# A change to a kernel

A Trainium2 kernel in raw Bass. Each change is traced through the code before it is run; then its result is given, and at the end why.

## The inputs

From the reference program:

~~~python
D_MODEL = 1024
BATCH = 1
SEQ = 256
DEPTH = 2
N_MIXERS = 2
N_SSM_LAYERS = (DEPTH + 1) // 2
N_ATTN_LAYERS = DEPTH // 2
RMS_EPS = 1e-6
SSM_GROUP = 16
SSM_GROUPS = D_MODEL // SSM_GROUP
SSM_STATE = 64
STEP_MIN = 1e-3
STEP_MAX = 1e-1
ATTN_HEAD_DIM = 64
ATTN_HEADS = D_MODEL // ATTN_HEAD_DIM
DILATED_GROUPS = ((128, 1), (512, 4), (2048, 16))
N_DIL_GROUPS = len(DILATED_GROUPS)
QKV_COLS = N_DIL_GROUPS * 3 * ATTN_HEADS * ATTN_HEAD_DIM
ATTN_BLOCK = 128
ROPE_THETA = 10000.0
PEER_HEADS = 8
PEER_N_KEYS = 128
PEER_N_EXPERTS = PEER_N_KEYS * PEER_N_KEYS
PEER_KEY_DIM = 256
PEER_HALF = PEER_KEY_DIM // 2
PEER_TOPK = 16
PEER_CHUNK = 128
kernel_name = "hybrid_s5_dilated_attn_peer"
_drawn_inputs = setup_inputs
def setup_inputs(seed: int = 0) -> dict:
    key = jax.random.key(seed)
    ks = jax.random.split(key, 20)
    f32 = jnp.float32
    nrm = jax.random.normal
    nA, nB = N_SSM_LAYERS, N_ATTN_LAYERS
    G, P, H = SSM_GROUPS, SSM_STATE, SSM_GROUP
    x = nrm(ks[0], (BATCH, SEQ, D_MODEL), f32)
    norm_mix = 1.0 + 0.02 * nrm(ks[1], (DEPTH, D_MODEL), f32)
    norm_ffn = 1.0 + 0.02 * nrm(ks[2], (DEPTH, D_MODEL), f32)
    norm_final = 1.0 + 0.02 * nrm(ks[3], (D_MODEL,), f32)
    s5_lam_re = -0.5 + 0.01 * nrm(ks[4], (nA, G, P), f32)
    s5_lam_im = jnp.pi * jnp.arange(P, dtype=f32) + 0.01 * nrm(ks[5], (nA, G, P), f32)
    s5_log_step = jax.random.uniform(ks[6], (nA, G), f32,
                                     minval=math.log(STEP_MIN), maxval=math.log(STEP_MAX))
    s5_b_re = nrm(ks[7], (nA, G, P, H), f32) * (2 * H) ** -0.5
    s5_b_im = nrm(ks[8], (nA, G, P, H), f32) * (2 * H) ** -0.5
    s5_c_re = nrm(ks[9], (nA, G, H, P), f32) * (2 * P) ** -0.5
    s5_c_im = nrm(ks[10], (nA, G, H, P), f32) * (2 * P) ** -0.5
    s5_d = nrm(ks[11], (nA, D_MODEL), f32)
    s5_w_glu = nrm(ks[12], (nA, D_MODEL, 2 * D_MODEL), f32) * D_MODEL ** -0.5
    attn_w_qkv = nrm(ks[13], (nB, D_MODEL, QKV_COLS), f32) * D_MODEL ** -0.5
    attn_w_o = nrm(ks[14], (nB, ATTN_HEADS * ATTN_HEAD_DIM, D_MODEL), f32) * (
        ATTN_HEADS * ATTN_HEAD_DIM) ** -0.5
    peer_w_q = nrm(ks[15], (DEPTH, D_MODEL, PEER_HEADS * PEER_KEY_DIM), f32) * D_MODEL ** -0.5
    peer_sub_keys = nrm(ks[16], (DEPTH, PEER_HEADS, 2, PEER_N_KEYS, PEER_HALF), f32) * PEER_HALF ** -0.5
    peer_u = nrm(ks[17], (DEPTH, PEER_N_EXPERTS, D_MODEL), f32) * D_MODEL ** -0.5
    peer_v = nrm(ks[18], (DEPTH, PEER_N_EXPERTS, D_MODEL), f32) * PEER_HEADS ** -0.5
    return {"x": x, "norm_mix": norm_mix, "norm_ffn": norm_ffn, "norm_final": norm_final,
            "s5_lam_re": s5_lam_re, "s5_lam_im": s5_lam_im, "s5_log_step": s5_log_step,
            "s5_b_re": s5_b_re, "s5_b_im": s5_b_im, "s5_c_re": s5_c_re, "s5_c_im": s5_c_im,
            "s5_d": s5_d, "s5_w_glu": s5_w_glu, "attn_w_qkv": attn_w_qkv, "attn_w_o": attn_w_o,
            "peer_w_q": peer_w_q, "peer_sub_keys": peer_sub_keys, "peer_u": peer_u,
            "peer_v": peer_v}
def setup_inputs(seed=0):
    import zlib
    import numpy as np
    out = dict(_drawn_inputs(seed))
    spreads = {}
    factors = {}
    for name, (base, spread) in spreads.items():
        noise = np.random.default_rng([zlib.crc32(name.encode()), seed]).standard_normal(out[name].shape)
        drawn = base * np.exp(spread * noise) if base else spread * noise
        out[name] = __import__('jax').numpy.asarray(drawn.astype(out[name].dtype))
    for name, factor in factors.items():
        out[name] = (out[name] * factor).astype(out[name].dtype)
    return out
~~~

## The kernel

This version passes the check below. Parts that the changes do not touch are left out, as marked.

~~~python
from collections import namedtuple
from contextlib import ExitStack
import numpy as np
import concourse.bass as bass
from concourse import mybir
F32 = mybir.dt.float32
U32 = mybir.dt.uint32
ALU = mybir.AluOpType
ACT = mybir.ActivationFunctionType
AX = mybir.AxisListType
P = 128
D = 1024
# ... lines 13 to 16 left out
GROUPS, STATE, GH = 64, 64, 16
PAIRS = GROUPS // 2
PPT = PAIRS // KT
HEADS, DH = 16, 64
DILATED = ((128, 1), (512, 4), (2048, 16))
NG = len(DILATED)
# ... lines 23 to 35 left out
NH = HEADS // 2
# ... lines 37 to 45 left out
M_AT = (0, NG * P)
M_ALL = NG * P + NG * 2 * P
# ... lines 48 to 55 left out
def build(nc, x, gains, lam, b_in, c_out, d_skip, w_glu, w_qkv, w_o, w_q, keys, experts, consts,
          masks, out):
    ctx = ExitStack()
    with ctx:
        def sb(name, shape, dt=F32):
            return ctx.enter_context(nc.sbuf_tensor(name, shape, dt))
        def sem(name):
            return ctx.enter_context(nc.semaphore(name))
# ... lines 64 to 76 left out
        rows = lay[:, :, 0].bitcast(U32)
        dots = sb("dots", [P, 2, 2])
        gelus = sb("gelus", [P, 2, 2])
        S = sb("S", [P, 2, 2, TG])
# ... lines 81 to 85 left out
        mx = sb("mx", [P, NC * HEADS])
        nmx = sb("nmx", [P, NC * HEADS])
        den = sb("den", [P, NC * HEADS])
        rden = sb("rden", [P, NC * HEADS])
        skip = sb("skip", [P, KT])
        ps = ctx.enter_context(nc.psum_tensor("ps", [P, 8, 512], F32))
# ... lines 92 to 96 left out
        def banks(a, b):
            return ps[:, a:b, :].rearrange("p b n -> p (b n)")
# ... lines 99 to 125 left out
        (lre, lim, step, xr, turn, whole, frac, sn, cs, lbre, lbim, dn, rdn, ta, tb, cre, cim,
# ... lines 127 to 147 left out
        K0 = view(area, 0, NG, 8, P)
        V0 = view(area, 3072, NG, D)
        K1 = view(area, 6144, NG, 4, P)
        V1 = view(area, 7680, NG, BLOCK)
        QT = view(area, 9216, NG, 4, P)
# ... lines 153 to 155 left out
        SS = [view(area, 10752 + 768 * i, 768) for i in range(2)]
        PT = [view(area, 12288 + 768 * i, 768) for i in range(2)]
        mask = view(area, 13824, 2 * NG * P)
# ... lines 159 to 185 left out
        var_ready = sem("var_ready")
        root_ready = sem("root_ready")
        normed = sem("normed")
        turned = sem("turned")
        hT_ready = sem("hT_ready")
        lam_dve = sem("lam_dve")
        lam_act = sem("lam_act")
        tab_dve = sem("tab_dve")
        x_ready = sem("x_ready")
        whole_ready = sem("whole_ready")
        tab_pool = sem("tab_pool")
        mg_ready = sem("mg_ready")
        tab_act = sem("tab_act")
        coef_ready = sem("coef_ready")
        c_ready = sem("c_ready")
        pool_step = sem("pool_step")
        zr_ready = sem("zr_ready")
        zi_ready = sem("zi_ready")
        z0_ready = sem("z0_ready")
        pool_prod = sem("pool_prod")
        ms_ready = sem("ms_ready")
        scanned = sem("scanned")
        cw_ready = sem("cw_ready")
        bu_ready = sem("bu_ready")
        bu_used = sem("bu_used")
        prod_ready = sem("prod_ready")
        y_ready = sem("y_ready")
        y_open = sem("y_open")
        y_base = sem("y_base")
        y_gelu = sem("y_gelu")
        sig_ready = sem("sig_ready")
        glu_done = sem("glu_done")
        q_copied = sem("q_copied")
        first_q = sem("first_q")
        score_done = sem("score_done")
        score_copied = sem("score_copied")
        best_ready = sem("best_ready")
        gate_exp = sem("gate_exp")
        sel_ready = sem("sel_ready")
        idx_ready = sem("idx_ready")
        first_rows = sem("first_rows")
        h_spread = sem("h_spread")
        hrep_ready = sem("hrep_ready")
        landed = [sem(f"landed{i}") for i in range(RING)]
        dots_ready = sem("dots_ready")
        gelu_ready = sem("gelu_ready")
        gated = sem("gated")
        s_ready = sem("s_ready")
        v_pe = sem("v_pe")
        peer_done = sem("peer_done")
        acc_roped = sem("acc_roped")
        acc_v = sem("acc_v")
        roped = sem("roped")
        qk_turned = sem("qk_turned")
        qk_copied = sem("qk_copied")
        s_done = sem("s_done")
        s_masked = sem("s_masked")
        nmx_ready = sem("nmx_ready")
        p_ready = sem("p_ready")
        p_turned = sem("p_turned")
        pT_copied = sem("pT_copied")
        pv_done = sem("pv_done")
        o_scaled = sem("o_scaled")
        o_turned = sem("o_turned")
        oT_ready = sem("oT_ready")
        wo_done = sem("wo_done")
        out_ready = sem("out_ready")
        out_done = sem("out_done")
        block = ctx.enter_context(nc.Block())
        class Gather:
            def __init__(self, slot):
                self.slot, self.done = slot, 0
            def at(self, phase, n):
                if phase is None:
                    return
                end = STEPS * phase + 2 * min(n, PAIRS_G)
# ... lines 262 to 267 stand in the diff
            last_phase = ph == 2 * NC - 1 and (i > 0 or heads[1] > 1)
            return QUARTERS * ph + i + 2 + last_phase
        FIRST = [(0, 0, (h, h + 1)) for h in range(QH)]
        LAST = [(2 * NC - 1, 0, (h, h + 1)) for h in range(QH)]
        BANKS0 = (5, 6, 7, 4)
        PARTS0_AT = (4, 5, 6, 7, 9, 13, 17, 21, 25, 27, 30, 34)
        S5_AT = 10, 14, 19, 23, 28, 32, 37, 41, 46
        ON_POOL = {5: 1, 6: 1}
        ACT_TURNS = 3
        SPREAD_TO = (2, 3, 2, 3, 2, 3, 4, 2)
        SPREAD_BEHIND = (None, None, 0, 1, 2, 3, None, 4)
        TOPK_PARTS = 4
        GLU_AT, NORM1_AT, WQ_AT = 46, 51, 54
        QKV_AT = 3, 27
        PARTS_AT = (1, 3, 4, 5, 7, 8, 9, 10, 11, 13, 14, 15)
# ... lines 283 to 288 stand in the diff
        LAST_PARTS = (None, None, None, None, 5, 7, 9, 11, 14, 17, 20, 23, 25, 28, 31, 34)
        LAST_NORM = 40
        @block.sync
        def _(sp):
            def load_gain(n):
                which = n % 2
                sp.dma_start(gains_at[which][:, :],
                             gains[n:n + 1, :].to_broadcast([P, D])).then_inc(gain_in[which], 16)
            def load_keys(layer):
                sp.dma_start(keysT[:, :, :], keys[layer]).then_inc(keys_in, 16)
            sp.dma_start(small[:, 0:3, :], lam).then_inc(lam_in, 16)
            sp.dma_start(con[:, 0:C_IOTA], consts[:, 0:C_IOTA]).then_inc(ramp_in, 16)
            sp.dma_start(X[:, 0, :], x[0:P, :]).then_inc(x_in[0], 16)
            load_gain(0)
            sp.dma_start(WB.rearrange("p a b c -> p (a b c)"), b_in).then_inc(wb_in, 16)
            sp.dma_start(craw[:, :, :, :], c_out).then_inc(craw_in, 16)
            sp.dma_start(con[:, C_IOTA:C_ALL], consts[:, C_IOTA:C_ALL]).then_inc(con_in, 16)
            sp.dma_start(skip[:, :], d_skip).then_inc(skip_in, 16)
            sp.dma_start(X[:, 1, :], x[P:2 * P, :]).then_inc(x_in[1], 16)
            def weights(layer, c, first, last):
                for i in range(first, last):
                    n = item(layer, c, i)
                    if layer == 0:
                        src = w_glu[i] if i < WQ0 else w_q[0, i - WQ0]
                    elif i < WO:
                        src = w_qkv[i]
                    elif i < WQ1:
                        src = w_o[i - WO]
                    else:
                        src = w_q[1, i - WQ1]
                    if n == 1:
                        sp.wait_ge(glu_used, 2)
                    if n >= 2:
                        sp.wait_ge(w_used, n - 1)
                    sp.dma_start(wt[:, n % 2].rearrange("p k n -> p (k n)"), src).then_inc(w_in[n % 2], 16)
            def next_gain(e, n):
                sp.wait_ge(normed, e + 1)
                load_gain(n)
            for i in range(4):
                sp.dma_start(wglu[i].rearrange("p k n -> p (k n)"), w_glu[i]).then_inc(glu_in[i], 16)
            weights(0, 0, 4, 5)
            load_gain(1)
            load_keys(0)
            weights(0, 0, 5, 6)
            sp.wait_ge(glu_used, 4)
            for i in range(2):
                sp.dma_start(wq_ring[i].rearrange("p k n -> p (k n)"), w_q[0, 2 + i]).then_inc(wq_in[i], 16)
            weights(0, 1, 0, 1)
            next_gain(norm_event(0, 1, 0), 2)
            sp.wait_ge(idx_ready, event(0, QUARTERS - 1))
            weights(0, 1, 1, 8)
            next_gain(norm_event(0, 1, 1), 3)
            for c in range(NC):
                weights(1, c, 0, 8)
# ... lines 343 to 345 left out
                n = NG * P * (c + 1)
                sp.dma_start(mask[:, 0:n], masks[:, M_AT[c]:M_AT[c] + n]).then_inc(mask_in, 16)
# ... lines 348 to 354 left out
        def _(pe):
            def slot(s):
                u, second = divmod(s, 2)
                if not second:
                    return
                phase, at = divmod(s, STEPS)
                n, j = divmod(at, QUAD)
# ... lines 362 to 364 left out
                for half in range(2):
                    for i in range(2):
                        t = j - 1 + i
                        last = pe.matmul(ps[TG * t:TG * (t + 1), half, :], S[:, u % 2, i, :],
                                         ring[:, (2 * u + i) % RING, D + half * 512:D + (half + 1) * 512],
                                         start=(n == 0), stop=(n == QUADS - 1), skip_group_check=True)
                last.then_inc(v_pe, 1)
            g = Gather(slot)
            def spread_block(phase, u, bank, behind):
                j, half = divmod(u, 2)
                rows_j = slice(TG * j, TG * (j + 1))
                if behind is not None:
                    pe.wait_ge(hrep_ready, 2 * QUAD * phase + behind + 1)
                pe.matmul(ps[:, bank, :], rep[rows_j, :], H[rows_j, half * 512:(half + 1) * 512],
                          start=True, stop=True, skip_group_check=True).then_inc(h_spread, 1)
# ... lines 380 to 419 left out
            def project_turned(n, bank, second_half=None, parts=(0, 1, 2, 3), done=None, w=None,
# ... lines 421 to 424 left out
                for k in range(KT):
                    if k == KT // 2 and second_half is not None:
                        pe.wait_ge(hT_ready, second_half + 1)
                    for m in parts:
                        last = pe.matmul(ps[:, bank, m * P:(m + 1) * P], w[:, k, m * P:(m + 1) * P],
                                         hT[:, k, :], start=(opens and k == 0 and m == parts[0]),
                                         stop=(k == KT - 1), skip_group_check=True)
# ... lines 432 to 465 left out
            def score_quarter(ph, i, heads=(0, QH)):
                pe.wait_ge(q_copied, event(ph, i, heads))
                bank = 4 + i + (heads == (1, 2))
                for m in range(2 * heads[0], 2 * heads[1]):
                    last = pe.matmul(ps[:, bank, m * P:(m + 1) * P], qT[:, i % 2, m, :],
                                     keysT[:, QHP * i + m, :], start=True, stop=True,
                                     skip_group_check=True)
# ... lines 473 to 484 left out
            def s5_bu(c, k):
# ... lines 486 to 490 left out
                for r in range(2):
                    for q in range(PPT):
                        quad = slice(32 * q, 32 * (q + 1))
                        last = pe.matmul(ps[:, 4 + q, r * P:(r + 1) * P], WB[quad, k, r, :],
                                         hT[quad, k, :], start=True, stop=True, skip_group_check=True)
# ... lines 496 to 498 left out
            def s5_y(c, k):
# ... lines 500 to 507 left out
                for i, (w, m) in enumerate(((0, p1), (0, p3), (1, p2), (1, p4))):
                    for q in range(PPT):
                        last = pe.matmul(ps[32 * q:32 * (q + 1), 2, 0:P],
                                         CW[:, PPT * k + q, w, :], m[:, q, :],
                                         start=False, stop=(i == 3),
                                         skip_group_check=True)
                last.then_inc(y_ready, 1)
            def glu_first(k):
                pe.wait_ge(y_gelu, k + 1)
                for i in (2, 0, 3, 1):
                    if k == 0:
                        pe.wait_ge(glu_in[i], 16)
                    if i == 1:
                        if k + 1 < KT:
                            pe.wait_ge(y_base, k + 2)
                        last = pe.matmul(ps[:, 2, P:512], gT[:, k, :], wglu[1][:, k, 0:384], start=False,
                                         stop=(k == KT - 1), skip_group_check=True)
                        if k == KT - 1:
                            last = glu_rest(k)
                    else:
                        bank = (3, None, 0, 1)[i]
                        last = pe.matmul(ps[:, bank, :], gT[:, k, :], wglu[i][:, k, :], start=(k == 0),
                                         stop=(k == KT - 1), skip_group_check=True)
                    if k == KT - 1:
                        last.then_inc(glu_used, 1)
            def glu_rest(k):
                return pe.matmul(ps[:, 4, 0:P], gT[:, k, :], wglu[1][:, k, 384:512], start=(k == 0),
                                 stop=(k == KT - 1), skip_group_check=True)
            def first_scores():
# ... lines 537 to 539 left out
                def score(count, bank, i, parts=(0, 1, 2, 3)):
                    pe.wait_ge(q_copied, count)
                    for m in parts:
                        last = pe.matmul(ps[:, bank, m * P:(m + 1) * P], qT[:, i % 2, m, :],
                                         keysT[:, QHP * i + m, :], start=True, stop=True,
                                         skip_group_check=True)
# ... lines 546 to 555 left out
                    pe.wait_ge(wq_in[i - 2], 16)
                    project_turned(None, BANKS0[i], done=wq_used, w=wq_ring[i - 2])
                g.at(0, 1)
                score(3, BANKS0[2], 2)
                score(4, BANKS0[3], 3)
                g.at(0, 2)
                project_turned(item(0, 0, WQ0 + 1), BANKS0[1])
                g.at(0, 3)
                score(5, BANKS0[1], 1)
            def layer0(gphase, c):
                e = norm_event(0, c, 0)
                if c == 0:
                    turn_halves(H, e, 0)
                    pe.wait_ge(half_copied, 1)
                    pe.wait_ge(wb_in, 16)
                else:
                    turn(H, e)
                    g.at(gphase, S5_AT[0])
                    pe.wait_ge(hT_ready, e + 1)
                    pe.wait_ge(best_ready, event(0, 1))
                    pe.wait_ge(score_copied, 1)
                s5_bu(c, 0)
                open_y()
                for k in range(KT):
                    g.at(gphase, S5_AT[k] + (1 if k else 2))
                    if k + 1 < KT:
                        s5_bu(c, k + 1)
                    g.at(gphase, S5_AT[k] + (2 if k else 3))
                    if c == 0 and k == KT - 1:
                        pe.wait_ge(bu_used, KT)
                        for n in range(k - 1):
                            glu_rest(n)
                    if c == 0 and k:
                        glu_first(k - 1)
                    if c == 0 and k == KT - 1:
                        glu_rest(k - 1)
                    s5_y(c, k)
                if c == 0:
                    glu_first(KT - 1)
                    first_scores()
                    return
                for i in range(4):
                    g.at(gphase, GLU_AT + i)
                    if i == 0:
                        pe.wait_ge(y_gelu, KT * (c + 1))
                    project(item(0, c, GLU + i), 4 + i, gT)
                peer_scores(gphase, 0, c, NORM1_AT, WQ_AT)
            def attn_turn(n):
                m = 2 * (n // 3) + n % 3
                pe.wait_ge(roped, m + 1)
                if m >= 2:
                    pe.wait_ge(qk_copied, m - 1)
                for j in range(4):
# ... lines 609 to 622 stand in the diff
                                         skip_group_check=True)
                last.then_inc(s_done, 1)
            def attn_pt(c, half, h):
                u = HEADS * c + NH * half + h
                pe.wait_ge(p_ready, u + 1)
# ... lines 628 to 634 stand in the diff
                u = HEADS * c + NH * half + h
                pe.wait_ge(pT_copied, u + 1)
                if h == 0 and u:
                    pe.wait_ge(o_scaled, 2 * c + half)
                n = NG * (c + 1)
                for j in range(n):
                    gr, kb = divmod(j, c + 1)
                    vv = (V0[:, gr, (NH * half + h) * DH:(NH * half + h + 1) * DH] if kb == 0 else
                          V1[:, gr, h * DH:(h + 1) * DH])
                    last = pe.matmul(ps[:, 7, h * DH:(h + 1) * DH], PT[u % 2][:, j * P:(j + 1) * P], vv,
                                     start=(j == 0), stop=(j == n - 1), skip_group_check=True)
                last.then_inc(pv_done, 1)
            def layer1(gphase, c):
                e = norm_event(1, c, 0)
                g.at(gphase, 1)
                pe.wait_ge(hrep_ready, 2 * QUAD * (gphase + 1))
                turn(H, e)
                for half in range(2):
                    base = QKV_AT[half]
                    for j in range(11):
                        g.at(gphase, base + j)
                        n = 9 * (2 * c + half) + j
                        if j < 9:
                            if j == 0 and half == 0:
                                pe.wait_ge(hT_ready, e + 1)
                            if j == 0 and half == 1:
                                pe.wait_ge(s_masked, HEADS * c + NH)
                            if j >= 2 and j % 3 == 1:
                                pe.wait_ge(acc_v, (n - 2) // 3 + 1)
                            elif j >= 2:
                                pe.wait_ge(acc_roped, 2 * ((n - 2) // 3) + (n - 2) % 3 + 1)
                            project(item(1, c, QKV + 9 * half + j), 2 + j % 2, hT)
                        if j == 2 and half == 0:
                            pe.wait_ge(best_ready, event(c + 1, 1))
                        if j >= 2 and (j - 2) % 3 < 2:
                            attn_turn(n - 2)
                    base = HEADS_AT + HALF_AT * half
                    for i in range(NH + 3):
                        g.at(gphase, base + i)
                        if i == 0:
                            pe.wait_ge(best_ready, event(c + 1, QUARTERS - 1))
                            pe.wait_ge(qk_copied, 6 * (2 * c + half + 1))
                            pe.wait_ge(acc_roped, 6 * (2 * c + half + 1))
                            pe.wait_ge(acc_v, 3 * (2 * c + half + 1))
                        if 2 <= i < NH + 2:
                            attn_pt(c, half, i - 2)
                        if i >= 3:
                            attn_pv(c, half, i - 3)
                        if i < NH:
                            attn_s(c, half, i)
                g.at(gphase, WO_AT)
                pe.wait_ge(o_scaled, 2 * (c + 1))
                for k in range(KT):
# ... lines 688 to 707 left out
        def _(act):
# ... lines 709 to 713 left out
            def slot(s):
                u, second = divmod(s, 2)
                if not second:
                    return
                phase, at = divmod(s, STEPS)
                n, j = divmod(at, QUAD)
# ... lines 720 to 739 left out
            def copy_block(phase, u, bank):
                j, half = divmod(u, 2)
                act.wait_ge(h_spread, 2 * QUAD * phase + u + 1)
                act.copy(hrep(phase, j)[:, half * 512:(half + 1) * 512], ps[:, bank, :]).then_inc(hrep_ready, 1)
# ... lines 744 to 758 left out
            def copy_turn(dst, src_ready, count, done):
                act.wait_ge(src_ready, count)
                act.copy(dst[:, :, :].rearrange("p k t -> p (k t)"), banks(2, 4)).then_inc(done, 1)
            def copy_half(half, event, use):
                if half == 0:
                    act.wait_ge(half_turned, use + 1)
                    act.copy(hT[:, 0:4, :].rearrange("p k t -> p (k t)"), ps[:, 2, :]).then_inc(half_copied, 1)
                else:
                    act.wait_ge(turned, event + 1)
                    act.copy(hT[:, 4:8, :].rearrange("p k t -> p (k t)"), ps[:, 3, :]).then_inc(hT_ready, 1)
# ... lines 769 to 784 left out
            def last_first_gates(gphase, ph, at_wq):
                for h in range(QH):
# ... lines 787 to 791 left out
                    act.copy(qT[:, 0, 2 * h:2 * h + 2].rearrange("p k t -> p (k t)"),
# ... lines 793 to 797 left out
            def copy_query(ph, i, n):
# ... lines 799 to 801 left out
                act.copy(qT[:, i % 2].rearrange("p k t -> p (k t)"),
                         ps[:, 4 + i, :]).then_inc(q_copied, 1)
            def gate_quarter(ph, i, heads=(0, QH), apart=None):
# ... lines 805 to 813 left out
                for j in range(QUAD):
                    for r in range(QUAD):
                        last = act.copy(lay[TG * r:TG * (r + 1), ph % NC, :, j, n:n + width],
                                        sel[TG * j:TG * (j + 1), :, at + width * r:at + width * (r + 1)])
                    if e == 1:
                        link(last)
                        act.copy(rows[:, 0, j, 0:width],
# ... lines 821 to 824 left out
                act.copy(rows[:, ph % NC, :, n:n + width],
# ... lines 826 to 837 left out
            def whole_turns(k):
                q = slice(PPT * k, PPT * (k + 1))
# ... lines 840 to 850 left out
            def spread_mag(k):
                if k >= 2:
                    act.wait_ge(zi_ready, k - 1)
                act.copy(MG[k % 2][:, :, 1:P], mag[:, PPT * k:PPT * (k + 1)].unsqueeze(2).to_broadcast(
                    [P, PPT, P - 1])).then_inc(mg_ready, 1)
            def table(k):
                q = slice(PPT * k, PPT * (k + 1))
# ... lines 858 to 864 left out
            def place_c():
                for w, scale in enumerate((1.0, -1.0)):
                    act.wait_ge(c_ready, w + 1)
                    for a in range(2):
                        half = slice(STATE * a, STATE * (a + 1))
# ... lines 870 to 881 left out
            def spread_step(k):
                if k:
                    act.wait_ge(scanned, k)
                act.copy(MS[:, :, 1:P], mag[:, PPT * k:PPT * (k + 1)].unsqueeze(2).to_broadcast(
                    [P, PPT, P - 1])).then_inc(ms_ready, 1)
            def first_layer0():
# ... lines 888 to 920 left out
                def copy_q(i, bank, parts=slice(0, QHP)):
                    act.copy(qT[:, i % 2, parts].rearrange("p k t -> p (k t)"),
                             ps[:, bank, P * parts.start:P * parts.stop]).then_inc(q_copied, 1)
                act.wait_ge(first_q, 1)
                copy_q(0, 4, slice(0, 2))
                act.wait_ge(z0_ready, KT)
                spread_h()
                gate_quarter(*FIRST[0])
                act.wait_ge(w_used, item(0, 0, WQ0) + 1)
                copy_q(0, BANKS0[0], slice(2, 4))
                gate_quarter(*FIRST[1])
                act.wait_ge(wq_used, 1)
                act.wait_ge(score_done, 2)
                copy_q(2, BANKS0[2])
                g.at(0, 1)
                act.wait_ge(wq_used, 2)
                copy_q(3, BANKS0[3])
                g.at(0, 3)
                act.wait_ge(w_used, item(0, 0, WQ0 + 1) + 1)
                act.wait_ge(score_done, 4)
                copy_q(1, BANKS0[1])
                for i in range(2):
                    last = act.copy(late_scores[i].rearrange("p a n -> p (a n)"), ps[:, BANKS0[2 + i], :])
                last.then_inc(score_copied, 1)
                g.at(0, PARTS0_AT[0])
                copy_turn(hT, turned, norm_event(0, 1, 0) + 1, hT_ready)
                g.at(0, PARTS0_AT[3])
                gate_quarter(0, 1, apart=(0, PARTS0_AT[3] + 1))
            def layer0(gphase, c):
                e = norm_event(0, c, 0)
                link(act.activation(MS[:, :, 0:1], ramp[:, 0:PPT].unsqueeze(2), ACT.Copy, scale=0.0))
                spread_step(0)
                g.at(gphase, S5_AT[0])
                act.wait_ge(hT_ready, e + 1)
                act.wait_ge(y_open, c + 1)
                base_y(c, 0)
                for n in range(S5_AT[0] + 1, S5_AT[KT] + 1):
                    g.at(gphase, n)
                    if n in PARTS0_AT[7::4]:
                        gate_quarter(0, PARTS0_AT.index(n) // TOPK_PARTS + 1, apart=(0, n + 1))
                    if n in S5_AT:
                        k = S5_AT.index(n) - 1
                        if k + 1 < KT:
                            spread_step(k + 1)
                        gelu_y(c, k)
                g.at(gphase, GLU_AT + 4)
                act.wait_ge(w_used, item(0, c, GLU + 4))
                act.activation(sig, banks(6, 8), ACT.Sigmoid).then_inc(sig_ready, 1)
                peer_scores(gphase, 0, c, NORM1_AT, WQ_AT)
            def exp_p(c, half, h):
                u, n = HEADS * c + NH * half + h, NG * P * (c + 1)
                act.wait_ge(nmx_ready, u + 1)
                act.activation(SS[u % 2][:, 0:n], SS[u % 2][:, 0:n], ACT.Exp, bias=nmx[:, u:u + 1],
                               scale=DH ** -0.5, accum_out=den[:, u:u + 1]).then_inc(p_ready, 1)
            def copy_pt(c, half, h):
                u, n = HEADS * c + NH * half + h, NG * P * (c + 1)
# ... lines 977 to 983 stand in the diff
                copy_turn(hT, turned, e + 1, hT_ready)
                for half in range(2):
                    base = QKV_AT[half]
                    for j in range(9 + 3):
                        g.at(gphase, base + j)
                        if half == 0 and base + j in PARTS_AT[3::4]:
                            gate_quarter(c + 1, PARTS_AT.index(base + j) // TOPK_PARTS + 1,
                                         apart=(gphase, base + j + 1))
                        if j >= 1 and j <= 9 and (j - 1) % 3 == 2:
                            act.wait_ge(w_used, item(1, c, QKV + 9 * half + j))
                            gr = (j - 1) // 3
                            dst = V0[:, gr, half * BLOCK:(half + 1) * BLOCK] if c == 0 else V1[:, gr, :]
                            act.copy(dst, ps[:, 2 + (j - 1) % 2, :]).then_inc(acc_v, 1)
                        if j >= 3 and (j - 3) % 3 < 2:
                            gr, k = divmod(j - 3, 3)
                            m = 6 * (2 * c + half) + 2 * gr + k
                            act.wait_ge(qk_turned, m + 1)
                            dst = (QT[:, gr] if k == 0 else
                                   K0[:, gr, 4 * half:4 * half + 4, :] if c == 0 else K1[:, gr])
                            act.copy(dst.rearrange("p m t -> p (m t)"), ps[:, 4 + m % 2, :]).then_inc(qk_copied, 1)
                    base = HEADS_AT + HALF_AT * half
                    if half == 0:
                        g.at(gphase, PARTS_AT[-1])
                        gate_quarter(c + 1, QUARTERS - 1, apart=(gphase, PARTS_AT[-1] + 1))
                    for i in range(1, NH + 3):
                        g.at(gphase, base + i)
                        if i - 1 < NH:
                            exp_p(c, half, i - 1)
                        if i >= 3:
                            copy_pt(c, half, i - 3)
                g.at(gphase, WO_AT + 1)
                copy_turn(gT, o_turned, c + 1, oT_ready)
                peer_scores(gphase, 1, c, WO_AT + 3, WO_AT + 7)
            act.wait_ge(lam_in, 16)
            act.activation(step, small[:, 2, :], ACT.Exp).then_inc(lam_act, 1)
            act.wait_ge(lam_dve, 1)
            act.activation(mag, xr, ACT.Exp).then_inc(lam_act, 1)
            act.wait_ge(lam_dve, 2)
            act.activation(sn, frac, ACT.Sin, scale=TWO_PI).then_inc(lam_act, 1)
            act.wait_ge(zeroed, 6)
            link(act.activation(absf, frac, ACT.Abs))
            act.activation(cs, absf, ACT.Sin, bias=half_pi[:, 0:1], scale=-TWO_PI).then_inc(lam_act, 1)
            root(0)
            first_layer0()
            layer0(0, 1)
            phase_end(0)
            root(norm_event(1, 0, 0))
            layer1(1, 0)
            phase_end(1)
            root(norm_event(1, 1, 0))
            layer1(2, 1)
            phase_end(2)
            last_gates()
# ... lines 1037 to 1039 left out
        def _(pool):
# ... lines 1041 to 1051 left out
            def turns(k):
                q, shape = slice(PPT * k, PPT * (k + 1)), [P, PPT, P]
                pool.tensor_tensor(sinT[:, q, :], spread(ramp, 1, shape), spread(frac[:, q], 2, shape),
                                   ALU.mult).then_inc(x_ready, 1)
            def part_of_turn(k):
                q = slice(PPT * k, PPT * (k + 1))
# ... lines 1058 to 1084 left out
            def last_state(k):
                q, end = slice(PPT * k, PPT * (k + 1)), slice(P - 1, P)
# ... lines 1087 to 1104 left out
            for s in range(2 * NC * STEPS):
                phase, at = divmod(s, STEPS)
                n, j = divmod(at, QUAD)
# ... lines 1108 to 1117 left out
                pool.indirect_dma_start(
                    ring[:, s % RING, :], None, experts[phase // NC],
                    bass.IndirectOffsetOnAxis(ap=rows[:, phase % NC, j, n:n + 1], axis=0)
                ).then_inc(landed[s % RING], 16)
        @block.vector
        def _(v):
# ... lines 1124 to 1128 left out
            def slot(s):
                u, second = divmod(s, 2)
                phase, at = divmod(s, STEPS)
                n, j = divmod(at, QUAD)
                c, b, i = phase % NC, u % 2, s % RING
                if not second:
# ... lines 1135 to 1141 left out
                last = v.tensor_tensor_reduce(ring[:, i, 0:D], ring[:, i, 0:D], hrep(phase, j),
                                              1.0, 0.0, ALU.mult, ALU.add, dots[:, b, second:second + 1])
                if not second:
# ... lines 1145 to 1147 left out
            def peer_end(phase):
# ... lines 1149 to 1153 left out
                v.tensor_tensor(X[:, c, :], X[:, c, :], banks(0, 2), ALU.add).then_inc(peer_done, 1)
# ... lines 1155 to 1172 left out
            def norm_halves(c, e):
# ... lines 1174 to 1180 left out
                for half in range(2):
                    cols = slice(half * 512, (half + 1) * 512)
# ... lines 1183 to 1185 left out
            def s5_lambda():
                v.wait_ge(lam_in, 16)
                v.wait_ge(lam_act, 1)
                v.tensor_tensor(xr, lre, step, ALU.mult).then_inc(lam_dve, 1)
                link(v.tensor_tensor(turn, lim, step, ALU.mult))
# ... lines 1191 to 1194 left out
            def s5_tables():
                v.wait_ge(ramp_in, 16)
                for k in range(1):
                    q = slice(PPT * k, PPT * (k + 1))
# ... lines 1199 to 1295 left out
            def first_layer0():
# ... lines 1297 to 1302 left out
                for half in range(2):
                    cols = slice(half * BLOCK, (half + 1) * BLOCK)
# ... lines 1305 to 1318 left out
            def layer0(gphase, c):
                for n in range(PARTS0_AT[0], S5_AT[KT] + 1):
                    g.at(gphase, n)
                    if n in PARTS0_AT:
                        i, part = divmod(PARTS0_AT.index(n), TOPK_PARTS)
# ... lines 1324 to 1338 left out
                link(v.tensor_tensor(sig, sig, banks(4, 6), ALU.mult))
# ... lines 1340 to 1368 left out
            def sum_pairs(ph, i, heads):
# ... lines 1370 to 1377 left out
                hs = slice(*heads)
                ms = slice(2 * heads[0], 2 * heads[1])
# ... lines 1380 to 1385 left out
            def best_of_sums(ph, i, heads):
                w = top_k_at(ph, i)
                cand2 = w.S2.rearrange("p (h two) n -> p h (two n)", two=2)
                hs = slice(*heads)
# ... lines 1390 to 1405 left out
            def find_experts(ph, i, heads):
                w = top_k_at(ph, i)
                e, nh = event(ph, i, heads), heads[1] - heads[0]
                ihalves = w.itopf.rearrange("p (h two) k -> p h two k", two=2)
                hs, steps = slice(*heads), slice(TOPK * heads[0], TOPK * heads[1])
                v.tensor_scalar(w.posi[:, hs], w.pos[:, hs], 4, None, ALU.logical_shift_right)
                link(v.tensor_scalar(w.posj[:, hs], w.pos[:, hs], TOPK - 1, None, ALU.bitwise_and))
                posf2 = w.posf.rearrange("p (two s) -> p two s", two=2)[:, :, steps]
                link(v.tensor_copy(posf2, w.posij[:, :, steps]))
                n = TOPK * nh
                eq = view(w.eq, 0, 2 * n, TOPK).rearrange("p (two s) k -> p two s k", two=2)
                shape = [P, 2, n, TOPK]
                link(v.tensor_tensor(eq, spread(posf2, 3, shape),
                                     iota.unsqueeze(1).unsqueeze(1).to_broadcast(shape), ALU.is_equal))
                for half in range(2):
                    eq4 = eq[:, half].rearrange("p (h k) i -> p h k i", h=nh)
                    last = v.tensor_tensor(eq4, eq4, spread(ihalves[:, hs, half, :], 2,
                                                            [P, nh, TOPK, TOPK]), ALU.mult)
                link(last)
                link(v.tensor_reduce(w.found[:, :, steps], eq, AX.X, ALU.add))
                if e > 1:
                    v.wait_ge(idx_ready, e - 1)
                v.scalar_tensor_tensor(out=sel[:, 0, steps], in0=w.found[:, 0, steps], scalar=float(NKEYS),
                                       in1=w.found[:, 1, steps], op0=ALU.mult, op1=ALU.add)
                v.wait_ge(gate_exp, e)
                link(v.tensor_reduce(w.gsum[:, hs], w.gex[:, hs], AX.X, ALU.add))
                link(v.reciprocal(w.grec[:, hs], w.gsum[:, hs]))
                v.tensor_tensor(sel[:, 1, steps].rearrange("p (h k) -> p h k", h=nh), w.gex[:, hs],
                                spread(w.grec[:, hs], 2, [P, nh, TOPK]), ALU.mult).then_inc(sel_ready, 1)
            def other_quarters(ph):
                for i in range(1, QUARTERS):
                    for part in range(TOPK_PARTS):
                        g.at(ph, LAST_PARTS[TOPK_PARTS * i + part])
                        top_k_part(ph, i, part)
            def rope(c, half, j):
                n = 9 * (2 * c + half) + j
                m = 2 * (n // 3) + n % 3
                v.wait_ge(w_used, item(1, c, QKV + 9 * half + j) + 1)
                shape = [P, NH, DH]
                acc, ra, rb, rr = [t.rearrange("p (h e) -> p h e", h=NH)
                                   for t in (ps[:, 2 + j % 2, :], RA, RB, RR[m % 2])]
                cos = con[:, C_COS + DH * c:C_COS + DH * (c + 1)]
                sin = con[:, C_SIN + DH * c:C_SIN + DH * (c + 1)]
                if m:
                    v.wait_ge(roped, m)
                v.tensor_tensor(ra, acc, spread(cos, 1, shape), ALU.mult)
                v.tensor_tensor(rb, acc, spread(sin, 1, shape), ALU.mult).then_inc(acc_roped, 1)
                v.wait_ge(acc_roped, m + 1)
                if m >= 2:
                    v.wait_ge(qk_turned, m - 1)
                lo, hi = slice(0, DH // 2), slice(DH // 2, DH)
                v.tensor_tensor(rr[:, :, lo], ra[:, :, lo], rb[:, :, hi], ALU.subtract)
                v.tensor_tensor(rr[:, :, hi], ra[:, :, hi], rb[:, :, lo], ALU.add).then_inc(roped, 1)
            def attn_mask(c, half, h):
                u, n = HEADS * c + NH * half + h, NG * P * (c + 1)
# ... lines 1461 to 1468 stand in the diff
                                ALU.mult).then_inc(nmx_ready, 1)
            def attn_scale(c, half):
                u = HEADS * c + NH * half
                v.wait_ge(pv_done, u + NH)
                v.wait_ge(p_ready, u + NH)
                link(v.reciprocal(rden[:, u:u + NH], den[:, u:u + NH]))
                v.tensor_tensor(O[:, half * BLOCK:(half + 1) * BLOCK].rearrange("p (h e) -> p h e", h=NH),
                                ps[:, 7, :].rearrange("p (h e) -> p h e", h=NH),
                                spread(rden[:, u:u + NH], 2, [P, NH, DH]), ALU.mult).then_inc(o_scaled, 1)
            def layer1(gphase, c):
                norm(gphase, 0, c, norm_event(1, c, 0), normed, h_spread, 2 * QUAD * (2 + c))
                for half in range(2):
                    base = QKV_AT[half]
                    for n in range(1 if half == 0 else base + 1, (PARTS_AT[-1] + 1, base + 11)[half]):
                        g.at(gphase, n)
                        if half == 0 and n in PARTS_AT:
                            i, part = divmod(PARTS_AT.index(n), TOPK_PARTS)
                            top_k_part(gphase, i + 1, part)
                        j = n - base - 2
                        if 0 <= j < 9 and j % 3 < 2:
                            rope(c, half, j)
                    base = HEADS_AT + HALF_AT * half
                    if half == 0:
                        v.wait_ge(mask_in, 16 * (c + 1))
                    for i in range(1, NH + 1):
                        g.at(gphase, base + i)
                        attn_mask(c, half, i - 1)
                    g.at(gphase, base + (NH + 2) + 1)
                    attn_scale(c, half)
                g.at(gphase, WO_AT + 3)
                v.wait_ge(w_used, item(1, c, WO + 2))
                v.tensor_tensor(X[:, c, :], X[:, c, :], banks(4, 6), ALU.add).then_inc(wo_done, 1)
                v.wait_ge(wo_done, c + 1)
                norm(gphase, WO_AT + 3, c, norm_event(1, c, 1), normed, None, 0)
                if c == 0:
                    top_k(gphase, WO_AT + 9, 2 + c, 0)
                    return
                for h in range(QH):
                    for part in range(TOPK_PARTS):
                        g.at(gphase, HEAD_PARTS[h][part])
                        top_k_part(LAST[h][0], 0, part, LAST[h][2])
            s5_lambda()
            s5_tables()
            v.wait_ge(x_in[0], 16)
            norm_halves(0, 0)
            first_layer0()
            norm_scale(1, norm_event(0, 1, 0), normed, h_spread, 2 * QUAD)
            top_k(None, 0, *FIRST[1])
            layer0(0, 1)
            peer_end(0)
            v.wait_ge(peer_done, 1)
            layer1(1, 0)
            peer_end(1)
            v.wait_ge(peer_done, 2)
# ... lines 1523 to 1530 left out
def _constants():
# ... lines 1532 to 1536 left out
    inv = np.float32(10000.0) ** (-np.arange(DH // 2, dtype=np.float32) / np.float32(DH // 2))
    ang = np.arange(SEQ, dtype=np.float32)[:, None] * inv.astype(np.float32)[None, :]
    for c in range(NC):
        a = np.tile(ang[c * P:(c + 1) * P], (1, 2))
        con[:, C_COS + DH * c:C_COS + DH * (c + 1)] = np.cos(a)
        con[:, C_SIN + DH * c:C_SIN + DH * (c + 1)] = np.sin(a)
    masks = np.zeros((P, M_ALL), np.float32)
    for c in range(NC):
        n = P * (c + 1)
        for g, (window, dilation) in enumerate(DILATED):
# ... lines 1547 to 1550 left out
def _layout(i):
# ... lines 1552 to 1554 left out
    step = np.repeat(i["s5_log_step"][0], STATE).reshape(GROUPS, STATE)
    lam = np.stack([by_state(i["s5_lam_re"][0]), by_state(i["s5_lam_im"][0]), by_state(step)], 1)
# ... lines 1557 to 1595 left out
~~~

## The check

Each version is built for the chip and then run in the instruction-level simulator with its race detector on. The run must end, and the outputs must be finite and agree with the reference within bounds. A version can fail by a data race, a semaphore race, a deadlock, NaN or inf, wrong values, a read of memory that it has not written, or a refusal by the build. The simulator fills memory that was never written with NaN and refuses most reads of bytes that still belong to an earlier tile.

## Change 1, to the kernel above

~~~diff
--- before.py
+++ after.py
@@ -262,6 +262,8 @@
                 while self.done < end:
                     self.slot(self.done)
                     self.done += 1
+        def score_at(c, h):
+            return (1024 if c else 512) * (h % 2)
         def event(ph, i, heads=(0, QH)):
             if ph == 0 and i == 0:
                 return heads[1]
@@ -283,6 +285,7 @@
         HEADS_AT = 17
         HALF_AT = 21
         WO_AT = 49
+        HEADS_BY_TWO = (1,)
         HEAD_PARTS = (58, 58, 59, 59), (60, 60, 61, 61)
         HEAD_GATE = 59, 61
         LATE_AT = None, (1, 2, 4), (6, 8, 10), (14, 16, 18)
@@ -609,14 +612,34 @@
                     last = pe.transpose(ps[:, 4 + m % 2, j * P:(j + 1) * P],
                                         RR[m % 2][:, j * P:(j + 1) * P], ident)
                 last.then_inc(qk_turned, 1)
+            def attn_s_two(c, half, h):
+                u = HEADS * c + NH * half + h
+                if h:
+                    pe.wait_ge(s_masked, u)
+                n = NG * (c + 1)
+                for j in range(n):
+                    for second in range(2):
+                        gr, kb = divmod(j, c + 1)
+                        rows = slice(DH * second, DH * (second + 1))
+                        at = score_at(c, h + second) + j * P
+                        kt = K0[rows, gr, 4 * half + h // 2, :] if kb == 0 else K1[rows, gr, h // 2, :]
+                        last = pe.matmul(ps[:, 2 + at // 512, at % 512:at % 512 + P],
+                                         QT[rows, gr, h // 2, :], kt, start=True, stop=True,
+                                         skip_group_check=True)
+                        if j == n - 1:
+                            last.then_inc(s_done, 1)
             def attn_s(c, half, h):
+                if c in HEADS_BY_TWO:
+                    if h % 2 == 0:
+                        attn_s_two(c, half, h)
+                    return
                 u = HEADS * c + NH * half + h
                 rows = slice(DH * (h % 2), DH * (h % 2 + 1))
                 if h >= 2 - c:
                     pe.wait_ge(s_masked, u - 1 + c)
                 for gr in range(NG):
                     for kb in range(c + 1):
-                        at = (1 - c) * 512 * (u % 2) + (gr * (c + 1) + kb) * P
+                        at = score_at(c, h) + (gr * (c + 1) + kb) * P
                         kt = K0[rows, gr, 4 * half + h // 2, :] if kb == 0 else K1[rows, gr, h // 2, :]
                         last = pe.matmul(ps[:, 2 + at // 512, at % 512:at % 512 + P],
                                          QT[rows, gr, h // 2, :], kt, start=True, stop=True,
@@ -628,7 +651,7 @@
                 if u:
                     pe.wait_ge(pT_copied, u)
                 for j in range(NG * (c + 1)):
-                    last = pe.transpose(ps[:, 5 + j // 4, (j % 4) * P:(j % 4 + 1) * P],
+                    last = pe.transpose(ps[:, 5 + (j + 2) // 4, ((j + 2) % 4) * P:((j + 2) % 4 + 1) * P],
                                         SS[u % 2][:, j * P:(j + 1) * P], ident)
                 last.then_inc(p_turned, 1)
             def attn_pv(c, half, h):
@@ -977,7 +1000,7 @@
                 act.wait_ge(p_turned, u + 1)
                 if u >= 2:
                     act.wait_ge(pv_done, u - 1)
-                act.copy(PT[u % 2][:, 0:n], banks(5, 7)[:, 0:n]).then_inc(pT_copied, 1)
+                act.copy(PT[u % 2][:, 0:n], banks(5, 7)[:, 2 * P:2 * P + n]).then_inc(pT_copied, 1)
             def layer1(gphase, c):
                 e = norm_event(1, c, 0)
                 g.at(gphase, 2)
@@ -1461,8 +1484,8 @@
                 v.wait_ge(s_done, u + 1)
                 if u >= 2:
                     v.wait_ge(p_turned, u - 1)
-                at = (1 - c) * 512 * (u % 2)
-                v.tensor_tensor_reduce(SS[u % 2][:, 0:n], banks(2, 4)[:, at:at + n], mask[:, 0:n],
+                at = score_at(c, h)
+                v.tensor_tensor_reduce(SS[u % 2][:, 0:n], banks(2, 6)[:, at:at + n], mask[:, 0:n],
                                        1.0, NEG, ALU.add, ALU.max, mx[:, u:u + 1]).then_inc(s_masked, 1)
                 v.wait_ge(s_masked, u + 1)
                 v.tensor_scalar(nmx[:, u:u + 1], mx[:, u:u + 1], -(DH ** -0.5), None,
~~~

### Trace

1. The hunks in order.
 - `score_at(c, h)` gives 512 columns (c=0) or 1024 columns (c=1) times head parity.
 - `HEADS_BY_TWO = (1,)` selects c=1.
 - `attn_s_two` issues the score matmuls of heads h and h+1 interleaved into `ps` from bank 2 on, and increments `s_done` once per head.
 - `attn_s` calls it for even h and returns at odd h. Its c=0 offset becomes `score_at`.
 - `attn_pt` moves its transposes two 128-column blocks further, in banks 5 and 6.
 - `copy_pt` reads `banks(5, 7)` from column 256.
 - `attn_mask` reads `banks(2, 6)` at `score_at(c, h)`.

2. c=0 addresses. `score_at(0,h)` is 0 or 512. HEADS=16 and NH=8 are even, so h%2 equals u%2 and the offset is the old one. With n=384, heads sit in bank 2 or bank 3. Transposes j=0,1 go to bank 5 columns 256 to 511, and j=2 goes to bank 6 columns 0 to 127. The copy reads 256 to 639 of the pair, exactly those blocks. This part agrees.

3. c=1 addresses. n=768. An even head takes 0 to 767: bank 2 whole, bank 3 columns 0 to 255. An odd head takes 1024 to 1791: bank 4 whole, bank 5 columns 0 to 255. No matmul crosses a bank, since each block is 128 wide at a multiple of 128. Transposes j=0,1 use bank 5 columns 256 to 511, and j=2..5 fill bank 6. The copy reads 256 to 1023 of `banks(5, 7)`. The bytes are disjoint, but bank 5 now has two users.

4. Are values and counts right in `attn_s_two`? `gr, kb = divmod(j, 2)` for j=0..5 gives the same block order as the old `gr * (c + 1) + kb`. Rows 0:64 serve the even head and 64:128 the odd one, with `h // 2` shared. `s_done` rises for head h at j=5, second=0, and for h+1 one matmul later. `attn_mask` waits `s_done >= u + 1`, so each mask waits for its own head. Counts match at h=0, 2 and 6.

5. Is reuse of the score columns protected? At h=2, `pe.wait_ge(s_masked, u)` has u=HEADS*c+8*half+2, meaning heads 0 and 1 are masked. At h=0 of half 1, the projection waited `s_masked, HEADS * c + NH`, and the turns use banks 4 and 5 only after it. At i=0 `qk_copied` reaches 6*(2c+half+1), so banks 4 and 5 are free of turned q and k. The WO stage waits `o_scaled`, which is behind every mask of the pass. Score bytes are protected.

6. Do the interleaved matmuls from different row halves meet in one bank? Second=0 writes banks 2 and 3, second=1 writes banks 4 and 5. The PSUM page warns against different row tiles in the same bank; here they differ. Between successive pairs the masks are waited for. Closed. `start=True` clears bits only, and neither scores nor transposes accumulate, so the shared bank 5 loses no partial sum.

7. Can it deadlock? PE trip i=2 does `attn_pt(0)`, then `attn_s_two(2)` waiting for mask 1. Mask 1 is DVE trip i=2 and needs `s_done` of head 1, issued at PE trip 0. Its SS wait, `p_turned, u - 1`, concerns the previous parity user, already turned. At trip i=4, mask 3 is needed, which needs the turn of head 1 from PE trip 3. At trip i=6, mask 5 needs the turn of head 3 from trip 5. No cycle appears in the printed waits. Several lines of the slot functions are left out.

8. Bank 5, DVE against PE: what orders mask 1 against `attn_pt(0)`? Mask 1 runs on DVE and reads 1024 to 1791 of `banks(2, 6)`, including bank 5 columns 0 to 255. `attn_pt(c, half, 0)` waits `pe.wait_ge(p_ready, u + 1)` and `pe.wait_ge(pT_copied, u)`. `p_ready` for head 0 follows `nmx_ready` for head 0, which DVE raises before it issues mask 1. `pT_copied` concerns earlier heads. Neither wait covers mask 1. The wait that would cover it, `pe.wait_ge(s_masked, u)` in `attn_s_two(2)`, stands after `attn_pt(0)` on PE. So PE may write bank 5 columns 256 to 511 while DVE reads columns 0 to 255 of the same bank and all 128 partitions.

9. Could the gather work order them by accident? DVE does `g.at(gphase, base + 2)` before mask 1, and PE does `g.at(gphase, base + 2)` before `attn_pt(0)`. Both place the two accesses after the same gather step, with no edge from mask 1 to PE. That makes them rather likely to be close in time. The middle trip repeats it: `attn_pt(2)` at i=4 waits `p_ready` of head 2, while mask 3 is DVE trip 4. The last pair, `attn_pt(6)` at i=8 against mask 7, is the same. Disjoint columns do not help: the PSUM page in the Trainium skill says a TensorE write and a VectorE read of one bank and quadrant collide even at different addresses.

10. Bank 5, ACT against PE: `copy_pt(0)` follows `exp_p(2)` on ACT. That waits for mask 2, hence for head 2's last score matmul, but not for head 3's last one (j=5, second=1), which writes bank 5 columns 128 to 255 just after. This window is narrow but also has no semaphore. ACT's `copy_pt(0)` and DVE's mask 3 can both read bank 5 as well, and nothing printed separates them.

11. Before the change, scores stayed in banks 2 and 3 and transposes in 5 and 6, so no mask shared a bank with `attn_pt`. The new sharing is therefore introduced by these hunks. The printed GLU code waits `pe.wait_ge(y_base, k + 2)` before writing other columns of bank 2, which is consistent with keeping engines apart by bank.

12. Weighing. Values, offsets, counts and progress hold. The fault met first is at c=1, half 0: mask 1 reads bank 5 while `attn_pt(0)` writes it, unordered. The narrower ACT windows of step 10 come later. The forecast is a data race in the form of a PSUM bank conflict. The remaining doubt is that the columns are disjoint, so a check by bytes alone would let it through.

Verdict before the run: it fails with a data race (chance of passing: 24 in 100).

### Result

The version failed with a data race.

~~~text
PsumBankConflict: PSUM bank conflict (core 0): PE WRITE(ps) and the earlier DVE READ(ps) both use PSUM bank 5, partitions 0-31, and nothing orders them: the earlier instruction is DVE instruction #1536 and engine PE is only synchronized with DVE instructions through #1535.
Prior Instruction I-11646 : DVE TENSOR_TENSOR_REDUCE_ADD_MAX wait:S[p_turned]>=16 out=[dt.float32@area_set+11520:[[15872, 128], [1, 768]], dt.float32@mx_set+17:[[32, 128], [1, 1]]] in=[dt.float32@ps_set+2048:[[4096, 128], [1, 768]], dt.float32@area_set+13824:[[15872, 128], [1, 768]], -300000000000000000000000000000000000000, 1] isa_opcode=174 verify=True op_name=TENSOR_TENSOR_REDUCE_ADD_MAX rd1_en=True subdim=0 shape=CustomDveShape.TTSS imm2=0.0 row=2 perf_max=0 stateful=False 
Current Instruction I-2691 :  PE Matmult wait:S[pT_copied]>=16 out=[dt.float32@ps_set+2816:[[4096, 128], [1, 128]]] in=[dt.float32@con_set:[[656, 128], [1, 128]], dt.float32@area_set+10752:[[15872, 128], [1, 128]]] start_tensor_calc=True stop_tensor_calc=True is_transpose=True tile_size=(128, 128) tile_position=(0, 0) 
~~~

## Trying a fix

Step 8 found this fault. Instruction #1536 is head 1's mask at c=1: `ps_set+2048` and 768 columns reach bank 5. The current transpose writes `ps_set+2816`, and PE knows DVE only through #1535. `attn_pt` needs that mask; step 10's score-to-`copy_pt` window needs closing too.

~~~diff
--- before.py
+++ after.py
@@ -651,4 +651,6 @@
                 if u:
                     pe.wait_ge(pT_copied, u)
+                if c in HEADS_BY_TWO and h % 2 == 0:
+                    pe.wait_ge(s_masked, u + 2)
                 for j in range(NG * (c + 1)):
                     last = pe.transpose(ps[:, 5 + (j + 2) // 4, ((j + 2) % 4) * P:((j + 2) % 4 + 1) * P],
@@ -1482,5 +1484,5 @@
             def attn_mask(c, half, h):
                 u, n = HEADS * c + NH * half + h, NG * P * (c + 1)
-                v.wait_ge(s_done, u + 1)
+                v.wait_ge(s_done, u + (2 if c in HEADS_BY_TWO and h % 2 == 0 else 1))
                 if u >= 2:
                     v.wait_ge(p_turned, u - 1)
~~~

Odd masks now precede the next even turn, and each already follows the odd turn before it through `p_turned`. That turn also waits for the preceding copy, so mask 3 follows `copy_pt(0)`. An even mask now waits for both heads' scores, which puts the copy behind them through `exp_p`. Both heads' matmuls are issued before either wait, so no cycle shows in printed code. Left-out gather slots remain the main risk. Chance of passing: 88 in 100.

The patched version passed the check.

The run confirms that the two waits together satisfy the check; neither was tested alone, and the patched version was not run on a chip. They cure the fault by ordering the accesses. The new `s_masked` wait binds at `h == 0`; later even heads already get that order from `pT_copied`. The raised `s_done` count adds an unneeded wait at `h == 0`. Some overlap of masks with PE work is given up.

## Why change 1 failed

The rule is the PSUM page's in the Trainium skill: different engines must be kept apart by bank and quadrant, disjoint columns included. Before the change no mask shared a bank with the transposes of `attn_pt`: scores stayed in banks 2 and 3, those transposes in 5 and 6.

A chip would be harmed when the accesses overlap: the page measured error 1004 and wrong reads. That is not run here.

The trace in hindsight. The forecast was right. Step 8 decided it.

Step 9 is false in "The middle trip repeats it" and in the "last pair": `attn_pt(2)` in half 0 waits `pT_copied` >= 18, raised by `copy_pt(1)`, which ACT issues after `exp_p(3)`, itself waiting for mask 3's `nmx_ready`. `attn_pt(6)` is likewise behind mask 7. Among the turns against these masks, the first of each half is the exposed one.

Step 10 is false in "nothing printed separates them": mask 3 waits `p_turned` >= 18, and that turn waits `pT_copied` >= 17, which is `copy_pt(0)`. Its other window, `copy_pt(0)` against head 3's last matmul, stands by the code, though no run reported it. The patched version closes it with the higher `s_done` count.

The result settles step 12's doubt about disjoint columns.

To carry over. When a change moves any PSUM access into a bank and quadrant that another engine uses, check ordering by bank and quadrant even for disjoint columns, and trace semaphores through the third engine separately for the first trip and for later ones.
